# A change to a kernel

A Trainium2 kernel in Tile. Each change is traced through the code before it is run; then its result is given, and at the end why.

## The inputs

From the reference program:

~~~python
D_MODEL = 2048
BATCH = 1
SEQ = 1024
DEPTH = 1
ATT_HEADS = 16
ATT_KV_HEADS = 2
ATT_HEAD_DIM = 64
ATT_GROUP = ATT_HEADS // ATT_KV_HEADS
ATT_WIDTH = ATT_HEADS * ATT_HEAD_DIM
ATT_KV_WIDTH = ATT_KV_HEADS * ATT_HEAD_DIM
WINDOW = 128
BLOCK = 128
ROPE_THETA = 10000.0
GLA_HEADS = 4
GLA_WIDTH = D_MODEL // 2
GLA_KEY_WIDTH = GLA_WIDTH // 2
GLA_DK = GLA_KEY_WIDTH // GLA_HEADS
GLA_DV = GLA_WIDTH // GLA_HEADS
GLA_RANK = 16
GLA_NORMALIZER = 16.0
GLA_CHUNK = 16
MIX_WIDTH = ATT_WIDTH + GLA_WIDTH
SPLIT_SIZES = (ATT_WIDTH, ATT_KV_WIDTH, ATT_KV_WIDTH, ATT_WIDTH,
               GLA_KEY_WIDTH, GLA_KEY_WIDTH, GLA_WIDTH, GLA_WIDTH, GLA_RANK)
IN_WIDTH = sum(SPLIT_SIZES)
DN_ALPHA = (2.0 * DEPTH) ** 0.25
DN_BETA = (8.0 * DEPTH) ** -0.25
LN_EPS = 1e-5
RMS_EPS = 1e-5
kernel_name = "hymba_swa_sink_gla_deepnorm"
_first_inputs = setup_inputs
_narrow_inputs = setup_inputs
~~~

The reference program's inputs, by name, type and shape:

~~~text
x: float32 [1, 1024, 2048]
w_in: float32 [1, 2048, 5392]
w_gk_up: float32 [1, 16, 512]
b_gk: float32 [1, 512]
attn_sinks: float32 [1, 16]
gla_norm_w: float32 [1, 256]
w_out: float32 [1, 2048, 2048]
ln_g: float32 [1, 2048]
ln_b: float32 [1, 2048]
~~~

## The kernel

This version passes the check below. Parts that the changes do not touch are left out, as marked.

~~~python
import numpy as np
from contextlib import ExitStack
import concourse.bass as bass
from concourse import mybir
from concourse._compat import with_exitstack
F32 = mybir.dt.float32
F32R = mybir.dt.float32r
I32 = mybir.dt.int32
AF = mybir.ActivationFunctionType
ALU = mybir.AluOpType
AX = mybir.AxisListType
PSUM = bass.MemoryType.PSUM
DRAM = bass.MemoryType.DRAM
P = 128
S = 1024
D = 2048
T = 512
NB = 4
KT = 16
HA = 16
NH = 4
RANK = 16
ALPHA = 2.0 ** 0.25
NEG = -1e30
LN_EPS = 1e-5
RMS_EPS = 1e-5
E_QA, E_KA, E_VA, E_ZA, E_QG, E_KG, E_ZG = 0, 8, 9, 10, 18, 22, 26
C_ID, C_MQ, C_MK, C_MC, C_LV = 0, 128, 256, 384, 512
LEVELS = [0, 1, 2, 4, 8, 16]
C_DUP = C_LV + 32 * len(LEVELS)
C_N = C_DUP + 1
ORDER = [
    "K V q0 k0 v0 a0 z0 a1 z1 g0 h0 a2 z2 q1 k1 v1 a3 z3 g1 h1 a4 z4 q2 k2 v2 a5 z5 g2 h2 a6 z6 q3 k3 v3 a7 z7 g3 h3",
    "K V q0 k0 v0 a0 z0 a1 z1 g0 h0 a2 z2 q1 k1 v1 a3 z3 g1 h1 a4 z4 q2 k2 v2 a5 z5 g2 h2 a6 z6 q3 k3 v3 a7 z7 g3 h3",
]
def constants():
    c = np.zeros((P, C_N), np.float32)
    i = np.arange(P)
    c[:, C_ID:C_ID + P] = np.eye(P)
    c[:, C_MQ:C_MQ + P] = i[None, :] > i[:, None]
    c[:, C_MK:C_MK + P] = i[:, None] > i[None, :]
    c[:, C_MC:C_MC + P] = i[:, None] <= i[None, :]
    j, q = (i % 32)[:, None], np.arange(32)[None, :]
    for n, h in enumerate(LEVELS):
        if h == 0:
            m = j == q
        else:
            m = (j // (2 * h) == q // (2 * h)) & (j % (2 * h) < h) & (q % (2 * h) >= h)
        c[:, C_LV + 32 * n:C_LV + 32 * n + 32] = m
    c[:, C_DUP] = -1.0 * (i % 32 >= RANK)
    return c
def rope_tables():
    half = 32
    inv = np.float32(1.0) / (np.float32(10000.0) ** (np.arange(half, dtype=np.float32) * np.float32(2.0) / np.float32(64)))
    ang = np.arange(S, dtype=np.float32)[None, :] * inv.astype(np.float32)[:, None]
    cos, sin = np.cos(ang).astype(np.float32), np.sin(ang).astype(np.float32)
    return np.tile(cos, (4, 1)), np.concatenate([-sin, sin, -sin, sin], 0)
@with_exitstack
def build(ctx: ExitStack, tc, xT, xr, w_e, w_v, w_gk, w_up, b_gk, cos_d, sin_d, cst_d, sinks, wn_d, w_out, g_d, b_d, out):
    nc = tc.nc
    V, A, G, PE, SP = nc.vector, nc.scalar, nc.gpsimd, nc.tensor, nc.sync
    raw_p = ctx.enter_context(tc.tile_pool(name="raw", bufs=4))
    w_p = ctx.enter_context(tc.tile_pool(name="wsp", bufs=8))
    x_p = ctx.enter_context(tc.tile_pool(name="xsp", bufs=16))
    dr_p = ctx.enter_context(tc.tile_pool(name="ydram", bufs=1, space=DRAM))
    mm = ctx.enter_context(tc.tile_pool(name="mm", bufs=3, space=PSUM))
    side = ExitStack()
    cp = side.enter_context(tc.tile_pool(name="cp", bufs=1))
    ap = side.enter_context(tc.tile_pool(name="ap", bufs=1))
    so = side.enter_context(tc.tile_pool(name="so", bufs=1, space=PSUM))
    sd = side.enter_context(tc.tile_pool(name="sd", bufs=3, space=PSUM))
    x0 = ExitStack()
    x0_p = x0.enter_context(tc.tile_pool(name="x0", bufs=8))
    def load(src, pool=None, pieces=1, ahead=2000):
        r = (pool or raw_p).tile([P, 2, 512], F32, name="raw", tag="raw")
        v = src.rearrange("p (u c) -> p u c", u=2)
        with tc.high_priority(ahead):
            for i in range(pieces):
                u = slice(2 * i // pieces, 2 * (i + 1) // pieces)
                ins = SP.dma_start(r[:, u], v[:, u])
                if ahead == 0:
                    tc.keep_in_program_order(ins)
        return [r[:, 0], r[:, 1]]
    def split(src, pool, tag):
        hi = pool.tile([P, 512], F32R, name=tag + "h", tag=tag + "h")
        lo = pool.tile([P, 512], F32R, name=tag + "l", tag=tag + "l")
        with tc.high_priority():
            A.copy(hi, src)
            V.tensor_tensor(lo, src, hi.bitcast(F32), ALU.subtract)
        return hi, lo
    def load_split(src, pool, tag, ahead=2000):
        out = []
        for i in range(src.shape[-1] // 1024):
            out += [split(u, pool, tag) for u in load(src[:, 1024 * i:1024 * i + 1024], ahead=ahead)]
        return out
    cst = cp.tile([P, C_N], F32, name="cst")
    ident = cst[:, C_ID:C_ID + P]
    wuph = cp.tile([P, 512], F32R, name="wuph")
    wupl = cp.tile([P, 512], F32R, name="wupl")
    bgk = cp.tile([P, NH], F32, name="bgk")
    sink = cp.tile([P, HA], F32, name="sink")
    wn = cp.tile([P, 2], F32, name="wn")
    nsink = cp.tile([P, HA], F32, name="nsink")
    wnh = cp.tile([P, 2], F32, name="wnh")
    neg = cp.tile([P, P], F32, name="neg")
    one = cp.tile([P, 1], F32, name="one")
    mhalf = cp.tile([P, 2], F32, name="mhalf")
    def load_consts():
        wup = x0_p.tile([P, 512], F32, name="wup", bufs=1)
        for t, src in ((cst, cst_d), (wup, w_up), (bgk, b_gk), (sink, sinks), (wn, wn_d)):
            tc.keep_in_program_order(SP.dma_start(t, src))
        V.tensor_scalar(nsink, sink, -1.0, None, ALU.mult)
        V.tensor_scalar(wnh, wn, 0.5, None, ALU.mult)
        A.copy(wuph, wup)
        V.tensor_tensor(wupl, wup, wuph.bitcast(F32), ALU.subtract)
        G.memset(neg, NEG)
        G.memset(one, 1.0)
        G.memset(mhalf, -0.5)
    kh = [cp.tile([P, 640], F32R, name=f"kh{g}") for g in range(2)]
    kl = [cp.tile([P, 640], F32R, name=f"kl{g}") for g in range(2)]
    vt = cp.tile([P, 5, P], F32, name="vt")
    st = [cp.tile([P, 256], F32, name=f"state{h}") for h in range(NH)]
    acc_a = cp.tile([P, NB, 32], F32, name="acc_a")
    G.memset(acc_a, 0.0)
    ah = cp.tile([P, NB, P], F32R, name="ah")
    G.tensor_copy(ah, acc_a.rearrange('p c i -> p (c i)').unsqueeze(1).to_broadcast([P, NB, P]))
    al = cp.tile([P, NB, P], F32R, name="al")
    G.tensor_copy(al, acc_a.rearrange('p c i -> p (c i)').unsqueeze(1).to_broadcast([P, NB, P]))
    td = [dr_p.tile([P, 16, 4, 256], F32, name=f"td{f}") for f in range(2)]
    ys_d = dr_p.tile([P, 8 * T], F32, name="ysum")
    yd = [[dr_p.tile([P, 4 * T], F32, name=f"yd{H}_{q}") for q in range(4)] for H in range(2)]
    def main_f(ws, xs):
        accs = [mm.tile([P, T], F32, name="acc", tag="mm") for _ in ws]
        for k in range(KT):
            xh, xl = xs[k]
            c = slice((k % 4) * P, (k % 4) * P + P)
            for acc, w in zip(accs, ws):
                wh, wl = w[k // 4]
                PE.matmul(acc, wh[:, c], xh, start=(k == 0), stop=False)
                PE.matmul(acc, wh[:, c], xl, start=False, stop=False)
                PE.matmul(acc, wl[:, c], xh, start=False, stop=(k == KT - 1))
        return accs
    def main_v(w, xs):
        acc = [mm.tile([P, 2, 256], F32, name="accv", tag="mm") for _ in range(2)]
        for k in range(KT):
            wh, wl = w[k // 2]
            c = slice((k % 2) * 256, (k % 2) * 256 + 256)
            xh, xl = xs[k]
            for tb in range(NB):
                o = acc[tb // 2][:, tb % 2]
                t = slice(tb * P, tb * P + P)
                PE.matmul(o, xh[:, t], wh[:, c], start=(k == 0 and tb % 2 == 0), stop=False, skip_group_check=True)
                PE.matmul(o, xh[:, t], wl[:, c], start=False, stop=False, skip_group_check=True)
                PE.matmul(o, xl[:, t], wh[:, c], start=False, stop=(k == KT - 1), skip_group_check=True)
        return acc
    def silu2(acc, pool, tag, bufs):
        t = pool.tile([P, T], F32, name=tag, tag=tag, bufs=bufs)
        A.activation(t, acc, AF.Tanh, scale=0.5)
        V.scalar_tensor_tensor(t, t, 1.0, acc, ALU.add, ALU.mult)
        return t
    def rope(acc, tabs):
        cos, sin = tabs
        q = ap.tile([P, T], F32, name="rq", tag="rq")
        A.copy(q, acc)
        sw = ap.tile([P, T], F32, name="rs", tag="rs")
        for a in range(4):
            b = a ^ 1
            SP.dma_start(sw[32 * a:32 * a + 32], q[32 * b:32 * b + 32])
        V.tensor_tensor(q, q, cos, ALU.mult)
        G.tensor_tensor(sw, sw, sin, ALU.mult)
        V.tensor_tensor(q, q, sw, ALU.add)
        return q
    def keys(acc, tabs, H):
        r = rope(acc, tabs)
        for g in range(2):
            a, b = slice(64 * g, 64 * g + 64), slice(64 * (1 - g), 64 * (1 - g) + 64)
            if H:
                for t in (kh[g], kl[g]):
                    V.tensor_copy(t[:, 0:P], t[:, T:T + P].bitcast(F32))
            A.copy(kh[g][a, P:], r[a])
            A.copy(kh[g][b, P:], r[a])
            V.tensor_tensor(kl[g][a, P:], r[a], kh[g][a, P:].bitcast(F32), ALU.subtract)
            V.tensor_tensor(kl[g][b, P:], r[a], kh[g][a, P:].bitcast(F32), ALU.subtract)
    def values(acc, H):
        v = ap.tile([P, T], F32, name="va", tag="rq")
        A.copy(v, acc)
        if H:
            V.tensor_copy(vt[:, 0], vt[:, NB])
        pt = sd.tile([P, NB, P], F32, name="vtp", tag="sd")
        for n in range(NB):
            PE.transpose(pt[:, n], v[:, n * P:n * P + P], ident)
        A.copy(vt[:, 1:], pt)
    def attention(t, acc, tabs, H):
        g = t // 4
        r = rope(acc, tabs)
        qs = []
        for u in range(2):
            q = ap.tile([P, T], F32R, name=f"qs{u}", tag=f"qs{u}")
# ... lines 199 to 204 left out
        po = so.tile([P, T], F32, name="po", tag="po")
        pms = []
        for u in range(2):
            hd = 2 * t + u
            s = ap.tile([P, NB, P], F32, name="s", tag=f"s{u}")
            for pb in range(2):
                ps = sd.tile([P, 2, 256], F32, name="ps", tag="sd")
# ... lines 212 to 226 left out
            nm = ap.tile([P, NB], F32, name="nm", tag="nm", bufs=2)
            es = ap.tile([P, NB], F32, name="es", tag="es", bufs=2)
            sm = ap.tile([P, NB], F32, name="sm", tag="sm", bufs=2)
# ... lines 230 to 237 left out
            pt = sd.tile([P, NB, P], F32, name="pt", tag="sd")
            for n in range(NB):
                PE.transpose(pt[:, n], s[:, n], ident)
            pm = ap.tile([P, NB, 2, P], F32, name="pm", tag=f"pm{u}")
# ... lines 242 to 254 left out
    def store_y(y, H, f):
        SP.dma_start(yd[H][f // 4][:, (f % 4) * T:(f % 4 + 1) * T], y)
    def attention_out(t, po, acc, H):
        sz = silu2(acc, ap, "sza", 1)
        V.scalar_tensor_tensor(sz, po, 0.5, sz, ALU.mult, ALU.mult)
        store_y(sz, H, t)
    def low_rank(acc, wgk, k, r):
        u = k % 4
        PE.matmul(acc[32 * u:32 * u + 32], wgk[:, 32 * k:32 * k + 32], r, start=(k < 4), stop=(k >= 12), tile_position=(0, 32 * u), skip_group_check=True)
    def diag(t, h, nb):
        return bass.AP(t.tensor, t.offset, [list(t.ap[0]), [2 * h, nb], [T + h, 2], [1, h]])
    def planes(t, h, nb):
        return bass.AP(t.tensor, t.offset, [list(t.ap[0]), [2 * h, nb], [h, 2], [1, h]])
    def totals(t, h, nb):
        return bass.AP(t.tensor, t.offset + T + 2 * h - 1, [list(t.ap[0]), [2 * h, nb], [-h, 2], [0, h]])
    def decays(hd, lr):
        dd = gp.tile([P, 2, T], F32, name="dd", tag="dd")
        G.memset(dd[:, 0], 0.0)
        ps = sd.tile([P, T], F32, name="gk", tag="sd")
        PE.matmul(ps, wuph[:, hd * P:hd * P + P], lr, start=True, stop=False)
        PE.matmul(ps, wupl[:, hd * P:hd * P + P], lr, start=False, stop=True)
        e = gp.tile([P, T], F32, name="ge", tag="w", bufs=4)
        A.activation(e, ps, AF.Abs, bias=bgk[:, hd:hd + 1])
        A.activation(e, e, AF.Exp, scale=-1.0)
        A.activation(e, e, AF.Ln, bias=one)
        V.tensor_scalar(dd[:, 1], ps, bgk[:, hd:hd + 1], 0.0, ALU.add, ALU.min)
        G.tensor_tensor(dd[:, 1], dd[:, 1], e, ALU.subtract)
        return dd
    def level_operand(kq, dd, h):
        nb = T // (2 * h)
        w = gp.tile([P, T], F32, name="w", tag="w", bufs=4)
        A.activation(planes(w, h, nb), diag(dd, h, nb), AF.Exp, scale=1.0 / 16.0)
        V.tensor_tensor(planes(w, h, nb), diag(kq, h, nb), planes(w, h, nb), ALU.mult)
        V.tensor_tensor(diag(dd, h, nb), diag(dd, h, nb), totals(dd, h, nb), ALU.add)
        return w
    def level_products(kq, w, h):
        left, right = (kq[:, 0], kq[:, 1]) if h == 0 else (w, w)
        m = max(h, 32)
        ps = sd.tile([P, NB, m], F32, name="pa", tag="sd")
# ... lines 294 to 313 left out
    NEAR, FAR = [1, 2, 4, 8], [16, 32, 64]
    def gla_near(kq, ws):
        for h in [0] + NEAR:
            level_products(kq, ws.get(h), h)
    def gla_far(kq, dd, ws):
# ... lines 319 to 324 left out
        A.activation(dd, dd, AF.Exp, scale=1.0 / 16.0)
        V.tensor_tensor(kq, kq, dd, ALU.mult)
        qd = parts_of(kq[:, 1], "qd", [P, T], "w")
        pt = sd.tile([P, NB, P], F32, name="pk", tag="sd")
# ... lines 329 to 331 left out
    def parts_of(src, name, shape, tag=None):
        hi = gp.tile(shape, F32R, name=name + "h", tag=tag or name + "h", bufs=4 if tag else 1)
        lo = gp.tile(shape, F32R, name=name + "l", tag=tag or name + "l", bufs=4 if tag else 1)
        A.copy(hi, src)
        V.tensor_tensor(lo, src, hi.bitcast(F32), ALU.subtract)
        return hi, lo
    def product3(out, left, right, start, stop):
        (lh, ll), (rh, rl) = left, right
        return [PE.matmul(out, lh, rh, start=start, stop=False, skip_group_check=True),
                PE.matmul(out, lh, rl, start=False, stop=False, skip_group_check=True),
                PE.matmul(out, ll, rh, start=False, stop=stop, skip_group_check=True)]
    def gla_pairs(hd, v, dd, kd, qd, H):
        if H:
            sp = parts_of(st[hd], "sp", [P, 256])
        for pr in range(2):
            on = gp.tile([P, 2, 256], F32, name="on", tag="on", bufs=2)
            po = so.tile([P, 2, 256], F32, name="pg", tag="pg")
            ss = gp.tile([P, 2], F32, name="ss", tag="ss", bufs=2)
            for i in range(2):
                c = 2 * pr + i
                first, last = H == 0 and c == 0, H == 1 and c == NB - 1
                t = slice(c * P, c * P + P)
                vc = [x[:, c] for x in v]
                a = product3(po[:, i], (ah[:, c], al[:, c]), vc, i == 0, first)
                if i == 0:
                    head = a.pop(0)
                if not first:
                    a += product3(po[:, i], [x[:, t] for x in qd], sp, False, True)
                for x in a:
                    order(x, head)
                if not last:
                    pk = sd.tile([P, 256], F32, name="pkv", tag="sd")
                    product3(pk, [x[:, c] for x in kd], vc, True, True)
                    if first:
                        V.tensor_copy(st[hd], pk)
                    else:
                        V.scalar_tensor_tensor(st[hd], st[hd], dd[:, 1, c * P + P - 1:c * P + P], pk, ALU.mult, ALU.add)
                    if c < NB - 1:
                        sp = parts_of(st[hd], "sp", [P, 256])
                A.activation(on[:, i], po[:, i], AF.Square, accum_out=ss[:, i:i + 1])
            rs = rsqrt(gp, ss, 256.0, RMS_EPS, 2)
            for i in range(2):
                V.tensor_scalar(on[:, i], po[:, i], rs[:, i:i + 1], None, ALU.mult)
            yield pr, on
    def order(ins, head):
        with_dep = mybir.DependencyInfo(mybir.DependencyClass.NoSync, mybir.DependencyReason.DATA)
        tc.add_manual_dep(ins.ins, head.ins.name, with_dep, reason="after the bank's first")
        return ins
    def rsqrt(pool, ss, count, eps, n):
        v = pool.tile([P, n], F32, name="rv", tag="rv", bufs=2)
        r = pool.tile([P, n], F32, name="rr", tag="rr", bufs=2)
        q = pool.tile([P, n], F32, name="rt", tag="rt", bufs=2)
        V.tensor_scalar(v, ss, 1.0 / count, eps, ALU.mult, ALU.add)
        G.tensor_tensor(r, v, mh_of(n), ALU.pow)
        V.tensor_tensor(q, r, r, ALU.mult)
        V.tensor_tensor(q, q, v, ALU.mult)
        V.tensor_scalar(q, q, -0.5, 1.5, ALU.mult, ALU.add)
        V.tensor_tensor(r, r, q, ALU.mult)
        return r
    mh = [mhalf]
    def mh_of(n):
        return mh[0][:, :n]
    def gla_out(hd, gen, sz, H):
        for pr, on in gen:
            pt = sd.tile([P, 2, 2, P], F32, name="po", tag="sd")
            for u in range(2):
                for i in range(2):
                    PE.transpose(pt[:, u, i], on[:, i, u * P:u * P + P], ident)
            for u in range(2):
                c = slice(2 * pr * P, 2 * pr * P + 2 * P)
                z = sz[u][:, c].rearrange("p (i q) -> p i q", i=2)
                V.scalar_tensor_tensor(z, pt[:, u], wnh[:, u:u + 1], z, ALU.mult, ALU.mult)
        for u in range(2):
            store_y(sz[u], H, 8 + 2 * hd + u)
    class Job:
        def __init__(self, src, H, kind, evac=None, later=()):
            self.src, self.H, self.kind, self.evac, self.later = src, H, kind, evac, later
    jobs = []
    ctxs = [dict(), dict()]
    def e_job(H, e, evac=None, later=()):
        jobs.append(Job([w_e[e]], H, "f", evac, later))
    def half_jobs(H):
        c = ctxs[H]
        def qa(t):
            def evac(acc):
                c["acc", t] = acc
            def later():
                c["po", t] = attention(t, c.pop(("acc", t)), c["tabs"], H)
            e_job(H, E_QA + t, evac, (None, later))
        def za(t):
            e_job(H, E_ZA + t, lambda acc: attention_out(t, c.pop(("po", t)), acc, H))
        def q_job(hd):
            def evac(acc):
                c["kq", hd] = gp.tile([P, 2, T], F32, name="kq", tag="kq")
                A.mul(c["kq", hd][:, 1], acc, 128.0 ** -0.5)
            e_job(H, E_QG + hd, evac)
        def k_job(hd):
            def evac(acc):
                A.copy(c["kq", hd][:, 0], acc)
                c["dd", hd] = decays(hd, c["lr"])
                c["ws", hd] = {h: level_operand(c["kq", hd], c["dd", hd], h) for h in NEAR}
            e_job(H, E_KG + hd, evac)
        def v_job(hd):
            def evac(acc):
                v = c["v", hd] = [gp.tile([P, NB, 256], F32R, name=f"vg{i}", tag=f"vg{i}") for i in range(2)]
                for i in range(2):
                    o = slice(2 * i, 2 * i + 2)
                    A.copy(v[0][:, o], acc[i])
                    V.tensor_tensor(v[1][:, o], acc[i], v[0][:, o].bitcast(F32), ALU.subtract)
            def near():
                gla_near(c["kq", hd], c["ws", hd])
                c["ws", hd] = {h: level_operand(c["kq", hd], c["dd", hd], h) for h in FAR}
            def far():
                kd, qd = gla_far(c["kq", hd], c["dd", hd], c["ws", hd])
                c["pairs", hd] = gla_pairs(hd, c["v", hd], c["dd", hd], kd, qd, H)
            def pair():
                c.setdefault(("on", hd), []).append(next(c["pairs", hd]))
            jobs.append(Job([w_v[hd][:, :2048], w_v[hd][:, 2048:]], H, "v", evac, (near, far, pair, pair)))
        def zg(hd, u):
            def evac(acc):
                c["sz", hd, u] = silu2(acc, gp, f"szg{u}", 1)
            def later():
                gla_out(hd, c["on", hd], [c["sz", hd, 0], c["sz", hd, 1]], H)
            e_job(H, E_ZG + 2 * hd + u, evac, (None, later) if u else ())
        def ka():
            e_job(H, E_KA, lambda acc: keys(acc, c["tabs"], H))
        def va():
            e_job(H, E_VA, lambda acc: values(acc, H))
        make = {"K": ka, "V": va, "q": q_job, "k": k_job, "v": v_job, "g": lambda hd: zg(hd, 0), "h": lambda hd: zg(hd, 1), "a": qa, "z": za}
        for j in ORDER[H].split():
            make[j[0]](*map(int, j[1:]))
    def load_tabs(H):
        cos = ap.tile([P, T], F32, name="cos", tag="cos")
        sin = ap.tile([P, T], F32, name="sin", tag="sin")
        SP.dma_start(cos, cos_d[:, H * T:(H + 1) * T])
        SP.dma_start(sin, sin_d[:, H * T:(H + 1) * T])
        ctxs[H]["tabs"] = (cos, sin)
    def new_lr(H):
        ctxs[H]["x"] = []
        ctxs[H]["lracc"] = mm.tile([P, T], F32, name="lracc", tag="mm")
    def evac_lr(H):
        acc = ctxs[H].pop("lracc")
        lr = cp.tile([P, T], F32R, name="lr", tag="lr")
        A.copy(lr, acc)
        V.scalar_tensor_tensor(lr, lr.bitcast(F32), cst[:, C_DUP:C_DUP + 1], acc, ALU.mult, ALU.add)
        ctxs[H]["lr"] = lr
    half_jobs(0)
    n0 = len(jobs)
    half_jobs(1)
    n = len(jobs)
    paired = {0, n0 - 2, n0, n - 2}
    parts = {}
    def load_first(srcs):
        rs = [(p or raw_p).tile([P, 2, 512], F32, name="raw", tag="raw") for p in (x0_p, None, None)]
        for u in range(2):
            for r, src in zip(rs, srcs):
                tc.keep_in_program_order(SP.dma_start(r[:, u], src[:, 512 * u:512 * u + 512]))
        return [[r[:, 0], r[:, 1]] for r in rs]
    def begin(H, i):
        c = ctxs[H]
        new_lr(H)
        parts[i], parts[i + 1] = [], []
        xr = []
        if H:
            with tc.high_priority(2000):
                c["wgk"] = cp.tile([P, KT * 32], F32, name="wgk", tag="lr")
                SP.dma_start(c["wgk"], w_gk)
        for q in range(4):
            for j in range(2):
                src = xT[H, q][:, 1024 * j:1024 * j + 1024]
                if H:
                    xr += load(src)
                elif q or j:
                    xr += load(src, x0_p, 1, 0)
                if j == 0 and q % 2 == 0:
                    ws = [jobs[i + n].src[0][:, 512 * q:512 * q + 1024] for n in range(2)]
                    if H or q:
                        wr = [load(w, ahead=2000 * H) for w in ws]
                    else:
                        xr, *wr = load_first([src] + ws)
            for n in range(2):
                parts[i + n].append(split(wr[n][q % 2], w_p, "w"))
            for k in range(4 * q, 4 * q + 4):
                if H:
                    with tc.high_priority():
                        low_rank(c["lracc"], c["wgk"], k, xr[k])
                c["x"].append(split(xr[k], x_p, "x"))
            if H == 0 and q == 1:
                c["wgk"] = cp.tile([P, KT * 32], F32, name="wgk", tag="lr")
                tc.keep_in_program_order(SP.dma_start(c["wgk"], w_gk))
        if H == 0:
            parts[2] = load_split(jobs[2].src[0], w_p, "w", 0)
            load_consts()
        load_tabs(H)
        return xr
    def weight_sums(n):
        f, k, u = n // 16, n % 16 // 2, n % 2
        c = slice((k % 4) * 512 + u * 256, (k % 4) * 512 + u * 256 + 256)
        r = raw_p.tile([P, 4, 256], F32, name="raw", tag="raw")
        b11, b12, b21, b22 = r[:, 0], r[:, 1], r[:, 2], r[:, 3]
        for t, (eg, q) in ((b11, (f, 0)), (b12, (2 + f, 0)), (b21, (f, 2)), (b22, (2 + f, 2))):
            SP.dma_start(t, w_out[eg, q + k // 4][:, c])
        G.tensor_tensor(b11, b12, b11, ALU.subtract)
        G.tensor_tensor(b12, b22, b12, ALU.subtract)
        G.tensor_tensor(b22, b22, b11, ALU.subtract)
        G.tensor_tensor(b21, b21, b22, ALU.subtract)
        SP.dma_start(td[f][:, n % 16], r)
    def get(i):
        if i not in parts:
            parts[i] = [w for src in jobs[i].src for w in load_split(src, w_p, "w")]
        return parts.pop(i)
    pending = []
    def run_later():
        due = [f for n, f in pending if n == 0]
        pending[:] = [(n - 1, f) for n, f in pending if n > 0]
        for f in due:
            f()
    i = 0
    while i < n:
        H = jobs[i].H
        if i in (0, n0):
            xr0 = begin(H, i)
        group = [i, i + 1] if i in paired else [i]
        ws = [get(j) for j in group]
        if jobs[i].kind == "v":
            accs = [main_v(ws[0], ctxs[H]["x"])]
        else:
            accs = main_f(ws, ctxs[H]["x"])
        if i == 0:
            for k in range(KT):
                low_rank(ctxs[0]["lracc"], ctxs[0]["wgk"], k, xr0[k])
        if i in (0, n0):
            evac_lr(H)
        if i == 0:
            x0.close()
            gp = side.enter_context(tc.tile_pool(name="gp", bufs=1, reuse_waits="tile"))
        run_later()
        for j, acc in zip(group, accs):
            if jobs[j].evac:
                jobs[j].evac(acc)
            for at, f in enumerate(jobs[j].later):
                if f and at == 0:
                    f()
                elif f:
                    pending.append((at - 1, f))
        if i > 5 and i % 2 == 0 and i // 2 - 3 < 32:
            weight_sums(i // 2 - 3)
        i += len(group)
    while pending:
        run_later()
    side.close()
    op = ctx.enter_context(tc.tile_pool(name="op", bufs=5, space=PSUM, reuse_waits="tile"))
    lp = ctx.enter_context(tc.tile_pool(name="lp", bufs=1, reuse_waits="tile"))
    r_p = ctx.enter_context(tc.tile_pool(name="res", bufs=2, reuse_waits="tile"))
    pre = [lp.tile([P, D], F32, name=f"pre{tb}") for tb in range(2 * NB)]
    stats = [lp.tile([P, 4, 6], F32, name=f"stats{tb}") for tb in range(2 * NB)]
    gb = lp.tile([P, D], F32, name="gb")
    bb = lp.tile([P, D], F32, name="bb")
    eps = lp.tile([P, 1], F32, name="eps")
    G.memset(eps, LN_EPS)
    def y_raw(h, g, k, tag):
        r = x_p.tile([P, T], F32, name="yr", tag=tag)
        with tc.high_priority(2000):
            SP.dma_start(r, yd[h][2 * g + k // 4][:, (k % 4) * T:(k % 4 + 1) * T])
        return r
    def y_part(i, k):
        at = {1: "00", 2: "01", 3: "01", 4: "11", 5: "10", 6: "10", 7: "00"}[i]
        a = y_raw(int(at[0]), int(at[1]), k, "xh")
        kept = ys_d[:, k * T:k * T + T]
        if i == 3:
            b = x_p.tile([P, T], F32, name="yr", tag="xl")
            with tc.high_priority(2000):
                SP.dma_start(b, kept)
            G.tensor_tensor(a, a, b, ALU.subtract)
        more = {5: ((1, 1, 1),), 6: ((1, 1, 1), (0, 0, -1)), 7: ((1, 0, -1),)}
        for n, (h, g, sign) in enumerate(more.get(i, ())):
            b = y_raw(h, g, k, "xl" if n % 2 == 0 else "xh")
            G.tensor_tensor(a, a, b, ALU.add if sign > 0 else ALU.subtract)
        if i == 6:
            A.dma_start(kept, a)
        return split(a, x_p, "x")
    def w_part(i, fp, q, pool, tag):
        r = raw_p.tile([P, 2, 512], F32, name="raw", tag="raw")
        with tc.high_priority(2000):
            if i in (1, 2, 3):
                eg, w = {1: (fp, 0), 2: (fp, 2), 3: (2 + fp, 2)}[i]
                src = w_out[eg, w + q // 2][:, (q % 2) * 1024:(q % 2) * 1024 + 1024]
                SP.dma_start(r, src.rearrange("p (u c) -> p u c", u=2))
            else:
                j = {5: 0, 7: 1, 4: 2, 6: 3}[i]
                SP.dma_start(r.rearrange("p u (h c) -> p (u h) c", h=2), td[fp][:, 4 * q:4 * q + 4, j])
        return [split(r[:, u], pool, tag) for u in range(2)]
    def product(acc, y, w, t, k, first, last):
        (yh, yl), (wh, wl) = y, w
        c = slice(t * P, t * P + P)
        PE.matmul(acc, yh[:, c], wh, start=(first and k == 0), stop=False, skip_group_check=True)
        PE.matmul(acc, yh[:, c], wl, start=False, stop=False, skip_group_check=True)
        PE.matmul(acc, yl[:, c], wh, start=False, stop=(last and k == 7), skip_group_check=True)
    def norm(tb, tail):
        z, r0 = pre[tb], tb * P
        mv = lp.tile([P, 2], F32, name="mv", tag="mv", bufs=2)
        V.bn_aggr(mv, stats[tb])
        v = lp.tile([P, 1], F32, name="rv", tag="rv", bufs=2)
        q = lp.tile([P, 1], F32, name="rt", tag="rt", bufs=2)
        rs = lp.tile([P, 1], F32, name="rr", tag="rr", bufs=2)
# ... lines 637 to 651 left out
    late = []
    def stat(tb, eg):
        V.bn_stats(stats[tb][:, eg], pre[tb][:, eg * 512:eg * 512 + 512])
    def residual(tb):
        r = r_p.tile([P, 1024], F32, name="res", tag="res")
        SP.dma_start(r, xr[tb * P:tb * P + P, 1024:])
        V.scalar_tensor_tensor(pre[tb][:, 1024:], r, ALPHA, pre[tb][:, 1024:], ALU.mult, ALU.add)
    FIRST, LAST = (1, 5), (4, 3)
# ... lines 660 to 680 left out
    accs = {}
    count = 0
    def banks(n):
        nonlocal count
        out = []
        for _ in range(n):
            pool, tag = (mm, "mm") if count % 8 < 3 else (op, "op")
            out.append(pool.tile([P, 512], F32, name="acco", tag=tag))
            count += 1
        return out
    seq = (1, 6, 7, 4, 5, 3, 2)
    ys = {(seq[0], k): y_part(seq[0], k) for k in range(2)}
    for n, i in enumerate(seq[:-1]):
# ... lines 694 to 703 left out
        for fp in range(2):
            if i in FIRST:
                accs[fp] = banks(NB)
            for k in range(8):
                if k % 2 == 0:
                    ws = w_part(i, fp, k // 2, w_p, "w")
                    for k2 in (k, k + 1):
                        if fp == 1:
                            ys[seq[n + 1], k2] = y_part(seq[n + 1], k2)
                        elif (i, k2) not in ys:
                            ys[i, k2] = y_part(i, k2)
                for t in range(NB):
                    product(accs[fp][t], ys[i, k], ws[k % 2], t, k, i in FIRST, i in LAST)
                if i == 3 and fp == 0 and k % 2:
                    norm(NB + k // 2, False)
            for t in range(NB):
                collect(i, fp, t, accs[fp][t])
    ws = []
    for q in range(4):
        ws += list(zip(w_part(2, 0, q, w_p, "w"), w_part(2, 1, q, x_p, "x")))
    for f in late:
        f()
    for ts in ((0, 1), (2,), (3,)):
        acc = {(t, fp): a for t in ts for fp, a in zip(range(2), banks(2))}
        whole = len(ts) == 1
        if not whole:
            for k in range(8):
                for t, fp in acc:
                    product(acc[t, fp], ys[2, k], ws[k][fp], t, k, True, True)
        for t in ts:
            for fp in range(2):
                if whole:
                    for k in range(8):
                        product(acc[t, fp], ys[2, k], ws[k][fp], t, k, True, True)
                collect(2, fp, t, acc[t, fp])
            norm(t, t == NB - 1)
def layouts(x, w_in, w_gk_up, b_gk, attn_sinks, gla_norm_w, w_out, ln_g, ln_b):
    f = lambda a: np.ascontiguousarray(np.asarray(a, np.float32))
    x, w = np.asarray(x)[0], np.asarray(w_in)[0]
    a = {}
    a["xT"] = f(x.reshape(2, T, 4, 4, P).transpose(0, 2, 4, 3, 1).reshape(2, 4, P, 4 * T))
    a["xr"] = f(x)
    cols = np.concatenate([w[:, :3328], w[:, 4352:5376]], 1)
    a["w_e"] = f(cols.reshape(KT, P, 34, P).transpose(2, 1, 0, 3).reshape(34, P, KT * P))
    a["w_v"] = f(w[:, 3328:4352].reshape(KT, P, NH, 256).transpose(2, 1, 0, 3).reshape(NH, P, KT * 256))
    gk = np.zeros((P, KT, 32), np.float32)
    gk[:, :, :RANK] = gk[:, :, RANK:] = w[:, 5376:].reshape(KT, P, RANK).transpose(1, 0, 2)
    a["w_gk"] = f(gk.reshape(P, KT * 32))
    up = np.zeros((4, 32, 512), np.float32)
    up[:, :RANK] = up[:, RANK:] = np.asarray(w_gk_up)[0]
    a["w_up"] = f(up.reshape(P, 512))
    a["b_gk"] = f(np.asarray(b_gk)[0].reshape(NH, P).T)
    a["cos"], a["sin"] = (f(t) for t in rope_tables())
    a["cst"] = constants()
    a["sinks"] = f(np.broadcast_to(np.asarray(attn_sinks)[0], (P, HA)))
    a["wn"] = f(np.asarray(gla_norm_w)[0].reshape(2, P).T)
    a["w_out"] = f(np.asarray(w_out)[0].reshape(4, 4, P, 4, 512).transpose(3, 0, 2, 1, 4).reshape(4, 4, P, 2048))
    a["g"] = f(np.broadcast_to(np.asarray(ln_g)[0], (P, D)))
    a["b"] = f(np.broadcast_to(np.asarray(ln_b)[0], (P, D)))
    return a
def kernel(**inputs):
    import concourse.bacc as bacc
    import concourse.tile as tile
    from concourse.bass_utils import run_bass_kernel_spmd
    nc = bacc.Bacc("TRN2", target_bir_lowering=False, num_devices=1)
    arrays, args = {}, []
    for name, a in layouts(**inputs).items():
        arrays[f"in_{name}_dram"] = a
        args.append(nc.dram_tensor(f"in_{name}_dram", a.shape, mybir.dt.from_np(a.dtype), kind="ExternalInput").ap())
    out = nc.dram_tensor("out_0_dram", (S, D), F32, kind="ExternalOutput").ap()
    with tile.TileContext(nc, schedule_with_timeline_sim=True) as tc:
        build(tc, *args, out)
    r = run_bass_kernel_spmd(nc, [arrays], core_ids=[0])
    return np.asarray(r.results[0]["out_0_dram"]).reshape(1, S, D)
~~~

## The check

Each version is built for the chip and then run in the instruction-level simulator with its race detector on. The run must end, and the outputs must be finite and agree with the reference within bounds. A version can fail by a data race, a semaphore race, a deadlock, NaN or inf, wrong values, a read of memory that it has not written, or a refusal by the build. The simulator fills memory that was never written with NaN and refuses most reads of bytes that still belong to an earlier tile. Tile gives a tile its slot at its first write; tiles of one tag take their slots in the order in which the code first writes them, while other ready work may be reordered; a deadlock over slots is found when the kernel is built.

## Change 1, to the kernel above

~~~diff
--- before.py
+++ after.py
@@ -29,10 +29,7 @@
 LEVELS = [0, 1, 2, 4, 8, 16]
 C_DUP = C_LV + 32 * len(LEVELS)
 C_N = C_DUP + 1
-ORDER = [
-    "K V q0 k0 v0 a0 z0 a1 z1 g0 h0 a2 z2 q1 k1 v1 a3 z3 g1 h1 a4 z4 q2 k2 v2 a5 z5 g2 h2 a6 z6 q3 k3 v3 a7 z7 g3 h3",
-    "K V q0 k0 v0 a0 z0 a1 z1 g0 h0 a2 z2 q1 k1 v1 a3 z3 g1 h1 a4 z4 q2 k2 v2 a5 z5 g2 h2 a6 z6 q3 k3 v3 a7 z7 g3 h3",
-]
+ORDER = "K V q0 k0 a0 z0 a1 z1 g0 h0 a2 z2 q1 k1 a3 z3 g1 h1 a4 z4 q2 k2 a5 z5 g2 h2 a6 z6 q3 k3 a7 z7 g3 h3"
 def constants():
     c = np.zeros((P, C_N), np.float32)
     i = np.arange(P)
@@ -66,20 +63,10 @@
     mm = ctx.enter_context(tc.tile_pool(name="mm", bufs=3, space=PSUM))
     side = ExitStack()
     cp = side.enter_context(tc.tile_pool(name="cp", bufs=1))
-    ap = side.enter_context(tc.tile_pool(name="ap", bufs=1))
-    so = side.enter_context(tc.tile_pool(name="so", bufs=1, space=PSUM))
-    sd = side.enter_context(tc.tile_pool(name="sd", bufs=3, space=PSUM))
-    x0 = ExitStack()
-    x0_p = x0.enter_context(tc.tile_pool(name="x0", bufs=8))
-    def load(src, pool=None, pieces=1, ahead=2000):
-        r = (pool or raw_p).tile([P, 2, 512], F32, name="raw", tag="raw")
-        v = src.rearrange("p (u c) -> p u c", u=2)
-        with tc.high_priority(ahead):
-            for i in range(pieces):
-                u = slice(2 * i // pieces, 2 * (i + 1) // pieces)
-                ins = SP.dma_start(r[:, u], v[:, u])
-                if ahead == 0:
-                    tc.keep_in_program_order(ins)
+    def load(src):
+        r = raw_p.tile([P, 2, 512], F32, name="raw", tag="raw")
+        with tc.high_priority(2000):
+            SP.dma_start(r, src.rearrange("p (u c) -> p u c", u=2))
         return [r[:, 0], r[:, 1]]
     def split(src, pool, tag):
         hi = pool.tile([P, 512], F32R, name=tag + "h", tag=tag + "h")
@@ -88,10 +75,10 @@
             A.copy(hi, src)
             V.tensor_tensor(lo, src, hi.bitcast(F32), ALU.subtract)
         return hi, lo
-    def load_split(src, pool, tag, ahead=2000):
+    def load_split(src, pool, tag):
         out = []
         for i in range(src.shape[-1] // 1024):
-            out += [split(u, pool, tag) for u in load(src[:, 1024 * i:1024 * i + 1024], ahead=ahead)]
+            out += [split(u, pool, tag) for u in load(src[:, 1024 * i:1024 * i + 1024])]
         return out
     cst = cp.tile([P, C_N], F32, name="cst")
     ident = cst[:, C_ID:C_ID + P]
@@ -106,9 +93,9 @@
     one = cp.tile([P, 1], F32, name="one")
     mhalf = cp.tile([P, 2], F32, name="mhalf")
     def load_consts():
-        wup = x0_p.tile([P, 512], F32, name="wup", bufs=1)
+        wup = raw_p.tile([P, 2, 512], F32, name="raw", tag="raw")[:, 0]
         for t, src in ((cst, cst_d), (wup, w_up), (bgk, b_gk), (sink, sinks), (wn, wn_d)):
-            tc.keep_in_program_order(SP.dma_start(t, src))
+            SP.dma_start(t, src)
         V.tensor_scalar(nsink, sink, -1.0, None, ALU.mult)
         V.tensor_scalar(wnh, wn, 0.5, None, ALU.mult)
         A.copy(wuph, wup)
@@ -128,6 +115,7 @@
     G.tensor_copy(al, acc_a.rearrange('p c i -> p (c i)').unsqueeze(1).to_broadcast([P, NB, P]))
     td = [dr_p.tile([P, 16, 4, 256], F32, name=f"td{f}") for f in range(2)]
     ys_d = dr_p.tile([P, 8 * T], F32, name="ysum")
+    vd = [[dr_p.tile([P, NB, 512], F32, name=f"vd{H}_{F}") for F in range(2)] for H in range(2)]
     yd = [[dr_p.tile([P, 4 * T], F32, name=f"yd{H}_{q}") for q in range(4)] for H in range(2)]
     def main_f(ws, xs):
         accs = [mm.tile([P, T], F32, name="acc", tag="mm") for _ in ws]
@@ -140,19 +128,6 @@
                 PE.matmul(acc, wh[:, c], xl, start=False, stop=False)
                 PE.matmul(acc, wl[:, c], xh, start=False, stop=(k == KT - 1))
         return accs
-    def main_v(w, xs):
-        acc = [mm.tile([P, 2, 256], F32, name="accv", tag="mm") for _ in range(2)]
-        for k in range(KT):
-            wh, wl = w[k // 2]
-            c = slice((k % 2) * 256, (k % 2) * 256 + 256)
-            xh, xl = xs[k]
-            for tb in range(NB):
-                o = acc[tb // 2][:, tb % 2]
-                t = slice(tb * P, tb * P + P)
-                PE.matmul(o, xh[:, t], wh[:, c], start=(k == 0 and tb % 2 == 0), stop=False, skip_group_check=True)
-                PE.matmul(o, xh[:, t], wl[:, c], start=False, stop=False, skip_group_check=True)
-                PE.matmul(o, xl[:, t], wh[:, c], start=False, stop=(k == KT - 1), skip_group_check=True)
-        return acc
     def silu2(acc, pool, tag, bufs):
         t = pool.tile([P, T], F32, name=tag, tag=tag, bufs=bufs)
         A.activation(t, acc, AF.Tanh, scale=0.5)
@@ -430,14 +405,11 @@
                 A.copy(c["kq", hd][:, 0], acc)
                 c["dd", hd] = decays(hd, c["lr"])
                 c["ws", hd] = {h: level_operand(c["kq", hd], c["dd", hd], h) for h in NEAR}
-            e_job(H, E_KG + hd, evac)
-        def v_job(hd):
-            def evac(acc):
+                r = raw_p.tile([P, NB, 256], F32, name="raw", tag="raw")
+                SP.dma_start(r, vd[H][hd // 2][:, :, hd % 2 * 256:hd % 2 * 256 + 256])
                 v = c["v", hd] = [gp.tile([P, NB, 256], F32R, name=f"vg{i}", tag=f"vg{i}") for i in range(2)]
-                for i in range(2):
-                    o = slice(2 * i, 2 * i + 2)
-                    A.copy(v[0][:, o], acc[i])
-                    V.tensor_tensor(v[1][:, o], acc[i], v[0][:, o].bitcast(F32), ALU.subtract)
+                A.copy(v[0], r)
+                V.tensor_tensor(v[1], r, v[0].bitcast(F32), ALU.subtract)
             def near():
                 gla_near(c["kq", hd], c["ws", hd])
                 c["ws", hd] = {h: level_operand(c["kq", hd], c["dd", hd], h) for h in FAR}
@@ -446,7 +418,7 @@
                 c["pairs", hd] = gla_pairs(hd, c["v", hd], c["dd", hd], kd, qd, H)
             def pair():
                 c.setdefault(("on", hd), []).append(next(c["pairs", hd]))
-            jobs.append(Job([w_v[hd][:, :2048], w_v[hd][:, 2048:]], H, "v", evac, (near, far, pair, pair)))
+            e_job(H, E_KG + hd, evac, (None, near, far, pair, pair))
         def zg(hd, u):
             def evac(acc):
                 c["sz", hd, u] = silu2(acc, gp, f"szg{u}", 1)
@@ -457,8 +429,8 @@
             e_job(H, E_KA, lambda acc: keys(acc, c["tabs"], H))
         def va():
             e_job(H, E_VA, lambda acc: values(acc, H))
-        make = {"K": ka, "V": va, "q": q_job, "k": k_job, "v": v_job, "g": lambda hd: zg(hd, 0), "h": lambda hd: zg(hd, 1), "a": qa, "z": za}
-        for j in ORDER[H].split():
+        make = {"K": ka, "V": va, "q": q_job, "k": k_job, "g": lambda hd: zg(hd, 0), "h": lambda hd: zg(hd, 1), "a": qa, "z": za}
+        for j in ORDER.split():
             make[j[0]](*map(int, j[1:]))
     def load_tabs(H):
         cos = ap.tile([P, T], F32, name="cos", tag="cos")
@@ -481,49 +453,26 @@
     n = len(jobs)
     paired = {0, n0 - 2, n0, n - 2}
     parts = {}
-    def load_first(srcs):
-        rs = [(p or raw_p).tile([P, 2, 512], F32, name="raw", tag="raw") for p in (x0_p, None, None)]
-        for u in range(2):
-            for r, src in zip(rs, srcs):
-                tc.keep_in_program_order(SP.dma_start(r[:, u], src[:, 512 * u:512 * u + 512]))
-        return [[r[:, 0], r[:, 1]] for r in rs]
     def begin(H, i):
         c = ctxs[H]
         new_lr(H)
         parts[i], parts[i + 1] = [], []
         xr = []
-        if H:
-            with tc.high_priority(2000):
-                c["wgk"] = cp.tile([P, KT * 32], F32, name="wgk", tag="lr")
-                SP.dma_start(c["wgk"], w_gk)
+        with tc.high_priority(2000):
+            c["wgk"] = cp.tile([P, KT * 32], F32, name="wgk", tag="lr")
+            SP.dma_start(c["wgk"], w_gk)
         for q in range(4):
             for j in range(2):
-                src = xT[H, q][:, 1024 * j:1024 * j + 1024]
-                if H:
-                    xr += load(src)
-                elif q or j:
-                    xr += load(src, x0_p, 1, 0)
+                xr += load(xT[H, q][:, 1024 * j:1024 * j + 1024])
                 if j == 0 and q % 2 == 0:
-                    ws = [jobs[i + n].src[0][:, 512 * q:512 * q + 1024] for n in range(2)]
-                    if H or q:
-                        wr = [load(w, ahead=2000 * H) for w in ws]
-                    else:
-                        xr, *wr = load_first([src] + ws)
+                    wr = [load(jobs[i + n].src[0][:, 512 * q:512 * q + 1024]) for n in range(2)]
             for n in range(2):
                 parts[i + n].append(split(wr[n][q % 2], w_p, "w"))
             for k in range(4 * q, 4 * q + 4):
-                if H:
-                    with tc.high_priority():
-                        low_rank(c["lracc"], c["wgk"], k, xr[k])
+                with tc.high_priority():
+                    low_rank(c["lracc"], c["wgk"], k, xr[k])
                 c["x"].append(split(xr[k], x_p, "x"))
-            if H == 0 and q == 1:
-                c["wgk"] = cp.tile([P, KT * 32], F32, name="wgk", tag="lr")
-                tc.keep_in_program_order(SP.dma_start(c["wgk"], w_gk))
-        if H == 0:
-            parts[2] = load_split(jobs[2].src[0], w_p, "w", 0)
-            load_consts()
         load_tabs(H)
-        return xr
     def weight_sums(n):
         f, k, u = n // 16, n % 16 // 2, n % 2
         c = slice((k % 4) * 512 + u * 256, (k % 4) * 512 + u * 256 + 256)
@@ -540,6 +489,108 @@
         if i not in parts:
             parts[i] = [w for src in jobs[i].src for w in load_split(src, w_p, "w")]
         return parts.pop(i)
+    v_st = ExitStack()
+    vo = v_st.enter_context(tc.tile_pool(name="vo", bufs=5, space=PSUM))
+    vp = v_st.enter_context(tc.tile_pool(name="vp", bufs=1))
+    xsum = [vp.tile([P, T], F32, name=f"xsum{k}") for k in range(8)]
+    wsum = [vp.tile([P, 2, 512], F32, name=f"wsum{k}") for k in range(4)]
+    us = {(i, t): vp.tile([P, 512], F32, name=f"u{i}{t}") for i in (1, 5, 7) for t in range(NB)}
+    def fetch(t, src, pieces=1):
+        with tc.high_priority(2000):
+            for u in range(pieces):
+                o = t[:, u:u + 1] if pieces > 1 else t
+                SP.dma_start(o, src[:, 512 * u:512 * u + 512].unsqueeze(1) if pieces > 1 else src)
+        return t
+    def v_x(i, k):
+        def block(h, g):
+            return xT[h, 2 * g + k // 4][:, (k % 4) * T:(k % 4 + 1) * T]
+        def raw(h, g, tag):
+            return fetch(x_p.tile([P, T], F32, name="yr", tag=tag), block(h, g))
+        if i in (1, 2, 4):
+            a = raw(*{1: (0, 0), 2: (0, 1), 4: (1, 1)}[i], "xh")
+        elif i == 7:
+            a = raw(0, 0, "xh")
+            G.tensor_tensor(a, a, raw(1, 0, "xl"), ALU.subtract)
+        else:
+            a = xsum[k]
+            if i == 5:
+                fetch(a, block(1, 0))
+            b = raw(*{5: (1, 1), 6: (0, 0), 3: (0, 1)}[i], "xl")
+            G.tensor_tensor(a, a, b, ALU.add if i == 3 else ALU.subtract)
+        return split(a, x_p, "x")
+    def v_w(i, kp):
+        def block(g, F):
+            return w_v[F, 2 * g + kp // 2][:, (kp % 2) * 1024:(kp % 2) * 1024 + 1024]
+        def raw(g, F):
+            r = raw_p.tile([P, 2, 512], F32, name="raw", tag="raw")
+            if i == 1 and kp == 0:
+                return fetch(r, block(g, F), 2)
+            return fetch(r, block(g, F).rearrange("p (u c) -> p u c", u=2))
+        if i in (1, 2, 3):
+            r = raw(*{1: (0, 0), 2: (1, 0), 3: (1, 1)}[i])
+        elif i == 7:
+            r = raw(0, 1)
+            G.tensor_tensor(r, r, raw(1, 1), ALU.add)
+        else:
+            r = wsum[kp]
+            if i == 5:
+                fetch(r, block(0, 0).rearrange("p (u c) -> p u c", u=2))
+            G.tensor_tensor(r, r, raw(*{5: (0, 1), 6: (1, 1), 4: (1, 0)}[i]), ALU.add)
+        return [split(r[:, u], w_p, "w") for u in range(2)]
+    def v_collect(i, t, acc):
+        u1, u5, u7 = (us[j, t] for j in (1, 5, 7))
+        if i == 1:
+            A.copy(u1, acc)
+        elif i == 2:
+            o = us[5, t]
+            A.copy(o, acc)
+            SP.dma_start(vd[0][0][:, t], o)
+        elif i == 7:
+            A.copy(u7, acc)
+        elif i == 5:
+            A.copy(u5, acc)
+        elif i == 6:
+            V.tensor_tensor(u1, u1, acc, ALU.add)
+            V.tensor_tensor(u7, u7, u1, ALU.add)
+            o = raw_p.tile([P, 512], F32, name="raw", tag="raw")
+            V.tensor_tensor(o, u5, u7, ALU.subtract)
+            SP.dma_start(vd[1][1][:, t], o)
+            V.tensor_tensor(u5, u5, u1, ALU.subtract)
+        else:
+            o = u7 if i == 4 else u5
+            V.tensor_tensor(o, o, acc, ALU.add)
+            SP.dma_start(vd[1 if i == 4 else 0][0 if i == 4 else 1][:, t], o)
+    v_seq = (1, 2, 7, 5, 6, 4, 3)
+    v_xs, v_acc, v_n = {}, None, 0
+    for vn, i in enumerate(v_seq):
+        if i != 2:
+            v_acc = []
+            for t in range(NB):
+                pool, tag = (mm, "mm") if v_n % 8 < 3 else (vo, "vo")
+                v_acc.append(pool.tile([P, 512], F32, name="accv", tag=tag))
+                v_n += 1
+        for k in range(8):
+            if (i, k) not in v_xs:
+                v_xs[i, k] = v_x(i, k)
+            if k % 2 == 0:
+                wv = v_w(i, k // 2)
+            if vn + 1 < len(v_seq):
+                v_xs[v_seq[vn + 1], k] = v_x(v_seq[vn + 1], k)
+            (xh, xl), (wh, wl) = v_xs[i, k], wv[k % 2]
+            for t in range(NB):
+                c = slice(t * P, t * P + P)
+                PE.matmul(v_acc[t], xh[:, c], wh, start=(k == 0 and i != 2), stop=False, skip_group_check=True)
+                PE.matmul(v_acc[t], xh[:, c], wl, start=False, stop=False, skip_group_check=True)
+                PE.matmul(v_acc[t], xl[:, c], wh, start=False, stop=(k == 7 and i != 1), skip_group_check=True)
+        for t in range(NB):
+            v_collect(i, t, v_acc[t])
+        if i == 1:
+            load_consts()
+    v_st.close()
+    ap = side.enter_context(tc.tile_pool(name="ap", bufs=1, reuse_waits="tile"))
+    gp = side.enter_context(tc.tile_pool(name="gp", bufs=1, reuse_waits="tile"))
+    so = side.enter_context(tc.tile_pool(name="so", bufs=1, space=PSUM, reuse_waits="tile"))
+    sd = side.enter_context(tc.tile_pool(name="sd", bufs=3, space=PSUM, reuse_waits="tile"))
     pending = []
     def run_later():
         due = [f for n, f in pending if n == 0]
@@ -550,21 +601,12 @@
     while i < n:
         H = jobs[i].H
         if i in (0, n0):
-            xr0 = begin(H, i)
+            begin(H, i)
         group = [i, i + 1] if i in paired else [i]
         ws = [get(j) for j in group]
-        if jobs[i].kind == "v":
-            accs = [main_v(ws[0], ctxs[H]["x"])]
-        else:
-            accs = main_f(ws, ctxs[H]["x"])
-        if i == 0:
-            for k in range(KT):
-                low_rank(ctxs[0]["lracc"], ctxs[0]["wgk"], k, xr0[k])
+        accs = main_f(ws, ctxs[H]["x"])
         if i in (0, n0):
             evac_lr(H)
-        if i == 0:
-            x0.close()
-            gp = side.enter_context(tc.tile_pool(name="gp", bufs=1, reuse_waits="tile"))
         run_later()
         for j, acc in zip(group, accs):
             if jobs[j].evac:
@@ -574,8 +616,8 @@
                     f()
                 elif f:
                     pending.append((at - 1, f))
-        if i > 5 and i % 2 == 0 and i // 2 - 3 < 32:
-            weight_sums(i // 2 - 3)
+        if i > 3 and i % 2 == 0 and i // 2 - 2 < 32:
+            weight_sums(i // 2 - 2)
         i += len(group)
     while pending:
         run_later()
@@ -745,7 +787,7 @@
     a["xr"] = f(x)
     cols = np.concatenate([w[:, :3328], w[:, 4352:5376]], 1)
     a["w_e"] = f(cols.reshape(KT, P, 34, P).transpose(2, 1, 0, 3).reshape(34, P, KT * P))
-    a["w_v"] = f(w[:, 3328:4352].reshape(KT, P, NH, 256).transpose(2, 1, 0, 3).reshape(NH, P, KT * 256))
+    a["w_v"] = f(w[:, 3328:4352].reshape(4, 4, P, 2, 512).transpose(3, 0, 2, 1, 4).reshape(2, 4, P, 2048))
     gk = np.zeros((P, KT, 32), np.float32)
     gk[:, :, :RANK] = gk[:, :, RANK:] = w[:, 5376:].reshape(KT, P, RANK).transpose(1, 0, 2)
     a["w_gk"] = f(gk.reshape(P, KT * 32))
~~~

### Trace

1. The hunks in order.
- `ORDER` becomes one string without the v jobs.
- `ap`, `so`, `sd` and `x0` no longer open at the top. `load` and `load_split` lose `pool`, `pieces` and `ahead`.
- `wup` becomes a `raw` tile, and the constant DMAs lose `keep_in_program_order`.
- New DRAM tiles `vd[H][F]`, `[128,4,512]`. `main_v` is removed.
- The `k` evac loads `vd` through a `raw` tile into `vg0`/`vg1`. Its `later` is `(None, near, far, pair, pair)`.
- `load_first` is removed, and `begin` takes one path for both halves.
- A new seven-product phase uses pools `vo` (5 PSUM banks) and `vp`. After it, `ap`, `gp`, `so` and `sd` open.
- The main loop loses its special cases, `weight_sums` is renumbered, and `w_v` is laid out anew.

2. Layout. `w.reshape(4,4,P,2,512).transpose(3,0,2,1,4)` puts row a*512+b*128+p, column F*512+c at `w_v[F,a][p, b*512+c]`. `v_w` reads `w_v[F, 2*g + kp // 2]` at column `(kp % 2) * 1024`. For kp=0, g=0 that is k tiles 0 and 1; for kp=3, g=1 it is a=3, b=2 and 3, which are k tiles 14 and 15. On the x side, `xT[h, 2*g + k//4]` at `(k%4)*T` for g=1, k=7 is q=3, j=3, tile 15. The contraction indices match.

3. Algebra: do the signs close? Write A for x (token half, K half), B for w.
- p1=A11·B11, p2=A12·B21, p7=(A11−A21)(B12+B22), p5=(A21−A22)(B11+B12).
- p6=(A21−A22−A11)(B11+B12+B22), p4=A22(B11+B12+B21+B22), p3=(A21−A22−A11+A12)B22.
- This is Winograd's form with A12, A22, B12, B21 negated. It requires C11=p1+p2, C21=p1+p6+p7+p4, C22=p5−(p1+p6+p7), C12=p5−p1−p6+p3.
- `v_collect(6)`: u1=p1+p6, u7=p7+u1, `o = u5 - u7` goes to `vd[1][1]`, then u5=p5−u1. At i=4 u7+p4 goes to `vd[1][0]`; at i=3 u5+p3 goes to `vd[0][1]`. All four agree.

4. Does each in-place sum hold the right value when it is split? `v_seq` is 1,2,7,5,6,4,3. `v_x(5,k)` is written while i=7 runs, `v_x(6,k)` while i=5 runs, `v_x(3,k)` while i=4 runs, so `xsum[k]` goes 5, 6, 3. `wsum` goes 5, 6, 4. Each update follows the earlier split in code, and the overwrite of a tile still being read is a tracked dependency. The first write is `fetch(a, block(1, 0))` or the `wsum` fetch, before any read.

5. PSUM groups. For i=1, `start` is true at k=0; `stop=(k == 7 and i != 1)` leaves the group open. `A.copy(u1, acc)` reads p1, and i=2 then adds without `start` into the same bank, giving p1+p2. The Trainium skill's PSUM page permits a synchronised read of a partial sum mid-group; the copy and the next matmul touch one tile, so they are ordered. Each accumulator is `[P,512]` fp32, a full 2 KiB bank, so no `start` clears another group. `us[5,t]` serves as staging at i=2; i=5 overwrites it after its DMA by the same tracking.

6. Banks: `mm` 3 + `vo` 5 = 8 in the phase. Afterwards `mm` 3 + `so` 2 (`po`, `pg`) + `sd` 3 = 8. `v_n` takes 24 tiles; numbers 0–2, 8–10, 16–18 use `mm`. Those of 8–10 (i=5) follow the collect of i=2, so slots come free in code order.

7. Slots: can `xh`, `xl`, `raw` or `w` lock?
- At step k of product i, before `v_x` of the next, live splits are 8−k of i and k of the next: 8. One raw input and one result make 10 of 16.
- `raw`, four slots: at most two are live in `v_w(7)`. The four `o` tiles at i=6 are each released by their store, and later loads stand after them in code.
- `begin(0)` now needs x, w, w, x: exactly four live. For q=1 the two w pieces stay and two x pieces come: four again. This is the H=1 path of before.
- `lracc` plus the paired accumulators fill the three `mm` slots.
No tile needs a later one before its own release.

8. Space in the phase, per partition: `raw` 16 KiB, `w_p` 32, `x_p` 64, `cp` about 32 (cst 2820 B, wuph/wupl 4096, kh/kl 10240, vt 2560, st 4096, acc_a, ah, al about 4.6 K, lr 2048, neg and small ones), `vp` 16+16+24=56. About 200 KiB against about 208, with over 5 KiB spare. Afterwards the pools are those of the old main loop, minus nothing and plus nothing. `vp` and `vo` close on top of the stack before `ap` opens, and the new pools take `reuse_waits="tile"`.

9. Jobs: each half has 34, so n0=34, n=68, `paired` = {0,32,34,66}. Even i are all visited. `weight_sums(i//2-2)` runs from i=4 (0) to i=66 (31): all 32 blocks of `td`.

10. Does the delayed chain arrive before use? k0 at index 3: near at a0, far at z0, pairs at a1 and z1; h0's `gla_out` runs at a2. For k1: near a3, far z3, pairs g1 and h1, `gla_out` at a4. For k3 the g3/h3 group is one trip: pair one runs there, and the second pair is left at count 0. Then h3 appends `gla_out` at count 0, behind it in the list. The next `run_later`, at the H=1 K/V trip or in the final `while pending`, calls the pair first. `c["on",3]` then holds both, within `bufs=2`.

11. Tags in the gated part: the next `kq`, `dd`, `vg`, `w` tiles are first made at q or k jobs, after the previous head's pairs in every case, the H boundary included (K V, then q0 k0). `lr`/`wgk` share one slot: H=0's last `decays` is at k3, before `begin(1)`.

12. The `vd` read: `vd[H][hd // 2][:, :, hd % 2 * 256:...+256]` into `[P,4,256]`; hd=3 gives F=1, columns 256–511, i.e. 768–1023. All four `vd` tiles are written in full before the first k job, and DRAM pool tiles are tracked. The split writes `F32R` from SBUF, legal on both engines.

13. Names: `ap`, `so`, `sd`, `gp` are closures bound before the first job runs; `load_tabs` is first called after `ap` opens. `load_consts` runs after i=1, ahead of `evac_lr` and `ident`. The v phase changes `i`, `t`, `c`, `k` at build level, but `i = 0` is set again before the loop and `n` stays untouched. GpSimd operands in the phase are all SBUF.

14. The lines left out (attention, collect, gla_far, kernel, level_products, norm, and part of the output loop) are unaltered by the diff and settle nothing here. The riskiest new access is the mid-group read of `v_acc` followed by accumulation at i=2; `start=(k == 0 and i != 2)` keeps the sum, and the tile's tracked read orders the two. No fault was found, and a pass is forecast, with some doubt over space and pool reuse.

Verdict before the run: it passes the check (chance of passing: 84 in 100).

### Result

The version passed the check. It also gave the right result on a Trainium2 chip.

## Why change 1 passed

A near version produced NaN or inf:

~~~text
NonfiniteError: yd0_0_105 has 65536 nan elements, 100%
~~~

From that version to this one:

~~~diff
--- before.py
+++ after.py
@@ -563,5 +563,5 @@
     v_seq = (1, 2, 7, 5, 6, 4, 3)
     v_xs, v_acc, v_n = {}, None, 0
-    for n, i in enumerate(v_seq):
+    for vn, i in enumerate(v_seq):
         if i != 2:
             v_acc = []
@@ -575,6 +575,6 @@
             if k % 2 == 0:
                 wv = v_w(i, k // 2)
-            if n + 1 < len(v_seq):
-                v_xs[v_seq[n + 1], k] = v_x(v_seq[n + 1], k)
+            if vn + 1 < len(v_seq):
+                v_xs[v_seq[vn + 1], k] = v_x(v_seq[vn + 1], k)
             (xh, xl), (wh, wl) = v_xs[i, k], wv[k % 2]
             for t in range(NB):
~~~

The easiest place to break was a Python name. `n = len(jobs)` is 68, and `while i < n` reads it after the added product phase. The phase's loop `for vn, i in enumerate(v_seq)` leaves it alone; the `i` it overwrites is restored by `i = 0`.

The near version had `for n, i in enumerate(v_seq)`. Seven products leave `n` at 6, so the job loop makes five trips: i = 0 (K and V together), 2, 3, 4, 5. Only z0 stores its two heads, at f = 0, into columns 0 to 511 of `yd[0][0]`. `weight_sums` is called only for i = 4.

The build goes through, and every name is bound. `y_part(1, k)` then reads `yd[0][0]` at `(k % 4) * T`. For k = 1 to 3 those blocks have no writer. One block is 128 × 512 = 65536 elements, which matches "yd0_0_105 has 65536 nan elements, 100%". Likely the k = 1 read is named; the message gives no columns.

The rule comes from the code, and the NaN fill from the check: a Python loop variable outlives its loop in the same function. The algebra, banks and slots are the same in both versions.

The trace in hindsight. Step 13 decided it: "`i = 0` is set again before the loop and `n` stays untouched" is exactly the point on which the near version fails. Step 9's n = 68 gives it weight.

No step that the verdict rests on was found false. Two slips are small: step 1 has `load_split` lose `pool` and `pieces`, but it loses only `ahead` and keeps `pool`; step 14 lists `kernel` among the lines left out, but it is printed in full. Recounted: 34 jobs a half, 24 accumulators, 8 banks in the phase and 8 after, 32 `weight_sums` calls, k tiles 14 and 15 in step 2, step 3's four outputs.

Step 14 named the mid-group read as riskiest; it held, while the name was the nearer break. The pass settles the doubts over space and pool reuse, and the chip run was right too. No step rested on left-out lines.

To carry over. When a straight-line phase with its own loops is added inside one large build function, list each loop variable it binds and check whether a later line, such as a `while` bound, still reads the old value.
